# A change to a kernel

A Trainium2 kernel in raw Bass. Each change is traced through the code before it is run; then its result is given, and at the end why.

## The inputs

From the reference program:

~~~python
D_MODEL = 1024
BATCH = 1
SEQ = 256
DEPTH = 2
N_MEM = 256
MLA_HEADS = 4
MLA_Q_RANK = 256
MLA_KV_RANK = 128
MLA_NOPE_DIM = 64
MLA_ROPE_DIM = 32
MLA_V_DIM = 64
FOX_HEADS = 6
FOX_HEAD_DIM = 64
FOX_GATE_BIAS_MEAN = 3.0
DIL_HEADS = 6
DIL_HEAD_DIM = 64
DILATED_PAIRS = ((128, 1), (512, 4), (2048, 16))
D_MIX = MLA_HEADS * MLA_V_DIM + FOX_HEADS * FOX_HEAD_DIM + DIL_HEADS * DIL_HEAD_DIM
IN_SPLITS = (MLA_Q_RANK, MLA_KV_RANK, MLA_ROPE_DIM,
             3 * FOX_HEADS * FOX_HEAD_DIM, FOX_HEADS,
             3 * DIL_HEADS * DIL_HEAD_DIM)
IN_COLS = sum(IN_SPLITS)
XATTN_HEADS = 4
N_EXPERTS = 16
N_GROUPS = 4
EXPERTS_PER_GROUP = N_EXPERTS // N_GROUPS
TOP_K = 2
D_EXPERT = 256
ROPE_THETA = 10000.0
Q_BLOCK = 128
DIL_BLOCK = 64
NORM_EPS = 1e-5
NEG_INF = -1e30
DEEPNORM_ALPHA = (2 * DEPTH) ** 0.25
DEEPNORM_BETA = (8 * DEPTH) ** -0.25
kernel_name = "hybrid_mla_fox_dilated_moe_deepnorm"
~~~

The reference program's inputs, by name, type and shape:

~~~text
x: float32 [1, 256, 1024]
mem: float32 [1, 256, 1024]
positions: int32 [1, 256]
w_in: float32 [2, 1024, 2726]
b_forget: float32 [2, 6]
mla_q_gain: float32 [2, 256]
mla_kv_gain: float32 [2, 128]
mla_w_uq: float32 [2, 256, 384]
mla_w_ukv: float32 [2, 128, 512]
w_mix_out: float32 [2, 1024, 1024]
ln_mix_g: float32 [2, 1024]
ln_mix_b: float32 [2, 1024]
xattn_w_q: float32 [2, 1024, 1024]
xattn_w_kv: float32 [2, 1024, 2048]
xattn_w_o: float32 [2, 1024, 1024]
ln_mem_g: float32 [2, 1024]
ln_mem_b: float32 [2, 1024]
router_w: float32 [1024, 16]
router_bias: float32 [16]
expert_w_gate: float32 [2, 16, 1024, 256]
expert_w_up: float32 [2, 16, 1024, 256]
expert_w_down: float32 [2, 16, 256, 1024]
ln_ffn_g: float32 [2, 1024]
ln_ffn_b: float32 [2, 1024]
~~~

## The kernel

This version passes the check below. Parts that the changes do not touch are left out, as marked.

~~~python
from contextlib import ExitStack
import numpy as np
import concourse.bass as bass
from concourse import mybir
F32 = mybir.dt.float32
F32R = mybir.dt.float32r
I32 = mybir.dt.int32
ALU = mybir.AluOpType
ACT = mybir.ActivationFunctionType
AX = mybir.AxisListType.X
P = 128
MLA_H, FOX_H, DIL_H, X_H = 4, 6, 6, 4
HD = 64
ROPE = 32
MLA_D, FOX_D, DIL_D = 96, 66, 64
QR, KVR = 256, 128
NE, NG, EPG, DE = 16, 4, 4, 256
# ... lines 18 to 21 left out
RAW = 12
SPL = 4
TURNED, VALUED = 3, 4
class Signal:
    def __init__(self, sem, per, ahead=0):
        self.sem, self.per, self.ahead = sem, per, ahead
    def at(self, layer, count):
        return layer * self.per + (self.ahead + count)
# ... lines 30 to 49 left out
def build(nc, x, mem, positions, w_in, b_forget, mla_q_gain, mla_kv_gain, mla_w_uq, mla_w_ukv, w_mix_out,
          ln_mix_g, ln_mix_b, xattn_w_q, xattn_w_kv, xattn_w_o, ln_mem_g, ln_mem_b, router_w, router_bias,
          expert_w_gate, expert_w_up, expert_w_down, ln_ffn_g, ln_ffn_b, out):
    _, T, DM = x.shape
    L = w_in.shape[0]
    TT = T // P
    KC = DM // P
    assert TT == 2 and KC == 8 and mem.shape[1] == T
    ALPHA = float((2 * L) ** 0.25)
    HEADS = MLA_H + FOX_H + DIL_H
# ... lines 60 to 69 left out
    index = {key: i for i, key in enumerate(stream)}
# ... lines 71 to 86 left out
    def lo_at(i):
        return RAW + i + 1
    def out_of_ring(i):
        return stream[i][1] == "MH0" or stream[i][1:] in (("U0", 0), ("U0", 1))
# ... lines 91 to 97 stand in the diff
    used_at = {i: n for n, i in enumerate(sorted(range(len(stream)), key=when_used))}
    def free_at(i):
        return SPL + used_at[i] + 1
    ring = [i for i in range(len(stream)) if not out_of_ring(i)]
    turn_of = {i: n for n, i in enumerate(ring)}
# ... lines 103 to 107 left out
    with ExitStack() as ctx:
        base = -(-nc.sbuf_base // 64) * 64
        place = [base]
        def sb(name, shape, dt=F32, at=None):
            size = int(np.prod(shape[1:])) * 4
            size = -(-size // 64) * 64
            if at is None:
                at = place[0]
                place[0] += size
            return nc.alloc_sbuf_tensor_at(name, shape, dt, offset=at), at + size
        raw, _ = sb("raw", [P, RAW, 1024])
        w_split, _ = sb("w_split", [P, 2, SPL, 1024], F32R)
        w_hi, w_lo = w_split[:, 0, :, :], w_split[:, 1, :, :]
        xs, _ = sb("xs", [P, TT, DM])
        xT_at = place[0]
        xT_hi, _ = sb("xT_hi", [P, KC, T], F32R)
        xT_lo, _ = sb("xT_lo", [P, KC, T], F32R)
        memT_hi, _ = sb("memT_hi", [P, KC, T], F32R)
        memT_lo, _ = sb("memT_lo", [P, KC, T], F32R)
        gb, _ = sb("gb", [P, 2, DM])
        ident, _ = sb("ident", [P, P])
# ... lines 129 to 132 left out
        ones, _ = sb("ones", [P, P], F32R)
# ... lines 134 to 141 left out
        st, _ = sb("st", [P, 8, 4])
# ... lines 143 to 148 left out
        earlier, _ = sb("earlier", [P, EPG, EPG])
# ... lines 150 to 172 left out
        kv_work = place[0]
        kTx, _ = sb("kTx", [P, KC, T])
        vx, _ = sb("vx", [P, TT, DM])
        head_work = place[0]
# ... lines 177 to 185 left out
        scaled, e6 = sb("scaled", [P, TT, DM], at=head_work + 4 * DM)
# ... lines 187 to 200 left out
        assert m6 <= m3
        junk_end, n1 = sb("junk_end", [P, DM], at=work)
        scaled_end, n2 = sb("scaled_end", [P, TT, DM], at=n1)
        assert n2 <= m2
# ... lines 205 to 210 stand in the diff
        silu, m3a = sb("silu", [P, 2, DE], at=m2a)
        aT_hi, m4a = sb("aT_hi", [P, 2, 2, P], F32R, at=m3a)
        aT_lo, m5a = sb("aT_lo", [P, 2, 2, P], F32R, at=m4a)
        rt, m6a = sb("rt", [P, 16, TT * NE], at=m5a)
        assert m6a <= xT_end
        ov_up, o1 = sb("ov_up", [P, KC, 2 * DE], at=work)
# ... lines 217 to 236 left out
        bank = [ctx.enter_context(nc.psum_tensor(f"bank{i}", [P, 512], F32)) for i in range(8)]
# ... lines 238 to 240 left out
        def signal(name, per, ahead=0):
            return Signal(sem(name), per, ahead)
# ... lines 243 to 265 left out
        def job_done(l, name):
            if name in turning:
                return turned.sem, turned.at(l, turning.index(name) + 1)
            return split_free, free_at(index[l, name, last_of[name]])
        def banks(l, name):
            return [bank[2 * pair[l][name]], bank[2 * pair[l][name] + 1]]
        early_kept = signal("early_kept", 1)
        keys_moved = signal("keys_moved", 1, 1)
        raw_in = [sem(f"raw_in{i}") for i in range(RAW)]
        hi_ready = sem("hi_ready")
        lo_ready = sem("lo_ready")
        split_free = sem("split_free")
        turned = signal("turned", 7)
        job_a = signal("job_a", evac_a[0][-1])
        job_v = signal("job_v", evac_v[0][-1])
        x_ready = signal("x_ready", 6, 2)
        ln_nmean = signal("ln_nmean", 6)
# ... lines 283 to 287 left out
        x_half = signal("x_half", 1)
# ... lines 289 to 293 left out
        ln_scaled = signal("ln_scaled", 6)
# ... lines 295 to 308 left out
        o_done = signal("o_done", HEADS + X_H)
        o_hi = signal("o_hi", HEADS // 2 + X_H)
        o_lo = signal("o_lo", HEADS // 2 + X_H)
        rms_step = signal("rms_step", 2)
        fz_v = signal("fz_v", 2)
# ... lines 314 to 321 stand in the diff
        ranked = signal("ranked", 2)
        sel_ready = signal("sel_ready", TT)
        gs_done = signal("gs_done", 1)
        gs_ready = signal("gs_ready", 1)
        xg_done = signal("xg_done", KC)
        xg_a = signal("xg_a", KC)
# ... lines 328 to 340 left out
        ov_in = [sem(f"ov_in{l}") for l in range(L)]
# ... lines 342 to 369 left out
        feat = lambda w: w.rearrange("(k p) n -> p k n", p=P)
# ... lines 371 to 406 left out
        def _(sp):
            def tokens(t):
                sp.dma_start(xs[:, t, :], x[0][t * P:(t + 1) * P, :]).then_inc(x_in[t], 16)
            tokens(0)
            def load(i):
                sp.wait_ge(lo_ready, lo_at(i - RAW))
                for dst, src in pieces_of(i):
                    sp.dma_start(dst, src).then_inc(raw_in[i % RAW], 16)
            def pieces_of(i):
                l, name, j = stream[i]
                slot = i % RAW
# ... lines 418 to 433 left out
                if name in ("MH0", "MH1"):
                    c0 = 0 if name == "MH0" else 256
                    return [(row.rearrange("p (k n) -> p k n", k=4), feat(xattn_w_kv[l])[:, 4 * j:4 * j + 4, c0:c0 + 256])]
                src, c0 = {"MK0": (xattn_w_kv, 0), "MK1": (xattn_w_kv, 512), "ME1": (xattn_w_kv, 512), "MV0": (xattn_w_kv, 1024),
                           "MV1": (xattn_w_kv, 1536), "WO0": (w_mix_out, 0), "WO1": (w_mix_out, 512),
                           "XQ0": (xattn_w_q, 0), "XQ1": (xattn_w_q, 512), "XO0": (xattn_w_o, 0),
                           "XO1": (xattn_w_o, 512)}[name]
# ... lines 441 to 446 stand in the diff
                    sp.dma_start(pos_i[:, :], positions[0].rearrange("(t p) -> p t", p=P),
                                 allow_slow_non_contiguous=True).then_inc(pos_in, 16)
                    sp.dma_start(mem_tok[:, :, :], mem[0].rearrange("(t p) d -> p t d", p=P)).then_inc(mem_in, 16)
            sp.wait_ge(x_ready.sem, x_ready.at(L - 1, 5))
            sp.dma_start(out[0][0:P, :], xs[:, 0, :]).then_inc(out_sent, 16)
            sp.wait_ge(end_half.sem, end_half.at(L - 1, 1))
            sp.dma_start(out[0][P:2 * P, 0:DM // 2], xs[:, 1, 0:DM // 2]).then_inc(out_sent, 16)
            sp.wait_ge(x_ready.sem, x_ready.at(L - 1, 6))
            sp.dma_start(out[0][P:2 * P, DM // 2:DM], xs[:, 1, DM // 2:DM]).then_inc(out_sent, 16)
            sp.wait_ge(out_sent, 48)
# ... lines 457 to 462 left out
        def split_hi(act, i):
            w = width(i)
            act.wait_ge(raw_in[i % RAW], landed_value[i])
            if i in turn_of:
                act.wait_ge(split_free, slot_freed(i))
            nc.scalar.activation(halves_of(i)[0][:, 0:w], raw[:, i % RAW, 0:w], ACT.Copy).then_inc(hi_ready, 1)
        def split_lo(dve, i):
            w = width(i)
            dve.wait_ge(hi_ready, hi_at(i))
            hi, lo = halves_of(i)
            nc.vector.tensor_tensor(lo[:, 0:w], raw[:, i % RAW, 0:w], hi[:, 0:w].bitcast(F32), ALU.subtract).then_inc(lo_ready, 1)
# ... lines 474 to 478 left out
        def _(pool):
            nc.gpsimd.memset(ident[:, :], 0.0).then_inc(ident_in, 1)
# ... lines 481 to 498 left out
            nc.gpsimd.memset(nmean[:, :], -1.0 / DM).then_inc(const_pool, 1)
# ... lines 500 to 516 left out
                def step(ins):
                    ins.then_inc(const_pool, 1)
                    steps[0] += 1
                    pool.wait_ge(const_pool, steps[0])
# ... lines 521 to 536 left out
            def rotate(l, dst, src, n_heads, half, step, n0):
# ... lines 538 to 540 left out
                x1, x2 = src[:, :, :, 0:half], src[:, :, :, half:2 * half]
# ... lines 542 to 545 left out
                nc.gpsimd.tensor_tensor(t[0], x1, c_, ALU.mult).then_inc(rope_step.sem, 1)
                nc.gpsimd.tensor_tensor(t[1], x2, s_, ALU.mult).then_inc(rope_step.sem, 1)
                nc.gpsimd.tensor_tensor(t[2], x1, s_, ALU.mult).then_inc(rope_step.sem, 1)
                nc.gpsimd.tensor_tensor(t[3], x2, c_, ALU.mult).then_inc(rope_step.sem, 1)
                pool.wait_ge(rope_step.sem, rope_step.at(l, n0 + 4))
                nc.gpsimd.tensor_tensor(dst[:, :, :, 0:half], t[0], t[1], ALU.subtract).then_inc(rope_step.sem, 1)
                nc.gpsimd.tensor_tensor(dst[:, :, :, half:2 * half], t[2], t[3], ALU.add).then_inc(rope_step.sem, 1)
            def norm(l, n, g_dram, b_dram):
                pool.wait_ge(x_ready.sem, x_ready.at(l, 2 * n))
# ... lines 555 to 568 left out
            pool.wait_ge(raw_in[index[0, "FV", 1] % RAW], landed_value[index[0, "FV", 1]])
            pool.nop().then_inc(paused_p, 1)
            small(0)
            pool.dma_start(rbias[:, :], router_bias.rearrange("(a n) -> a n", a=1).to_broadcast([P, NE])).then_inc(bias_in, 16)
            pool.wait_ge(mem_in, 16)
            for l in range(L):
# ... lines 575 to 579 left out
                pool.wait_ge(job_a.sem, job_a.at(l, evac_a[l][job["A"]]))
                pool.nop().then_inc(paused_p, 1)
                sq = sm1[:, 0:2, :]
                nc.gpsimd.tensor_scalar(sq, sq, 1.0, EPS, ALU.mult, ALU.add).then_inc(rms_step.sem, 1)
# ... lines 584 to 590 left out
                pool.wait_ge(job_a.sem, job_a.at(l, evac_a[l][job["UQ"]]))
                rotate(l, mq[:, :, :, HD:HD + ROPE], mq[:, :, :, HD:HD + ROPE], MLA_H, 16, 2, 6)
                for t in range(TT):
                    nc.gpsimd.tensor_copy(mk[:, t, :, HD:HD + ROPE],
                                          kf[:, t, 0:ROPE].unsqueeze(1).to_broadcast([P, MLA_H, ROPE]))\
                        .then_inc(rope_step.sem, 1)
                if l == 0:
                    dilated_masks()
                for n, (name, q) in enumerate((("DQ", dq), ("DK", dk))):
                    pool.wait_ge(job_a.sem, job_a.at(l, evac_a[l][job[name]]))
# ... lines 601 to 606 stand in the diff
                with pool.If(over > 0):
                    pool.wait_ge(split_free, free_at(index[l, f"D{NE - 1}", 1]))
                    pool.nop().then_inc(paused_p, 1)
                    with pool.Fori(0, EPG) as e:
# ... lines 611 to 615 left out
                        pool.dma_start(ov_down[:, :, :], feat(expert_w_down[l].rearrange("(g e) k n -> g e k n", g=NG)[which][e])).then_inc(ov_in[l], 16)
        @block.scalar
        def _(act):
# ... lines 619 to 628 left out
            def wait_job(l, name):
                act.wait_ge(*job_done(l, name))
            def turn_x(l, name, t):
                wait_job(l, name)
                for h, b in enumerate(banks(l, name)):
                    nc.scalar.activation(xT_hi[:, 4 * h:4 * h + 4, t * P:(t + 1) * P],
                                         b[:, :].rearrange("p (k m) -> p k m", k=4), ACT.Copy).then_inc(job_a.sem, 1)
            def turn_later(l):
                for h, b in enumerate(banks(l, "XT1")):
# ... lines 638 to 641 left out
                    nc.scalar.activation(xT_hi[:, 4 * h:4 * h + 4, P:2 * P],
                                         b[:, :].rearrange("p (k m) -> p k m", k=4), ACT.Copy).then_inc(job_a.sem, 1)
            def keep_tokens(l, t):
                act.wait_ge(x_ready.sem, x_ready.at(l, TT + t + 1))
                nc.scalar.activation(xs_hi[:, t, :], xs[:, t, :], ACT.Copy).then_inc(xs_a.sem, 1)
            def copy_job(l, name, dst, w):
                wait_job(l, name)
                for t, b in enumerate(banks(l, name)):
                    nc.scalar.activation(dst(t), w(b), ACT.Copy).then_inc(job_a.sem, 1)
# ... lines 651 to 659 left out
            def evac_pT(l, h):
                act.wait_ge(pt_done.sem, pt_done.at(l, h + 1))
                act.wait_ge(o_done.sem, o_done.at(l, h - 1))
                nc.scalar.activation(turned_of(h), B_PT[:, 0:3 * P], ACT.Copy).then_inc(pT_ready.sem, 1)
            def exps(l, h):
# ... lines 665 to 668 left out
                for t in range(TT):
                    if h < HEADS:
                        act.wait_ge(s_masked.sem, s_masked.at(l, 2 * h + t + 1))
                        sl = slice(0, P) if t == 0 else slice(P, 3 * P)
                        src, scale = probs_of(h)[:, sl], -1.0
                    else:
                        sl = slice(t * T, (t + 1) * T)
                        src, scale = score_bank(h)[:, sl], 1.0 / 16.0
# ... lines 677 to 679 left out
            def evac_o(l, h):
                if h < HEADS:
                    n = h // 2
                    act.wait_ge(o_done.sem, o_done.at(l, h + 1))
# ... lines 684 to 739 left out
            for l in range(L):
# ... lines 741 to 752 left out
                for t, b in enumerate(banks(l, "A")):
                    for g, (c0, n) in enumerate(((0, QR), (QR, KVR))):
                        nc.scalar.activation(junk[:, t * 512 + c0:t * 512 + c0 + n], b[:, c0:c0 + n], ACT.Square,
                                             scale=float(n) ** -0.5, accum_out=sm1[:, g, t:t + 1]).then_inc(job_a.sem, 1)
# ... lines 757 to 785 left out
                nc.scalar.activation(st[:, 7, 1:2], mhalf[:, 0:1], ACT.Exp).then_inc(warmed, 1)
                for i in turns[l][1]:
                    split_hi(act, i)
                for s in range(HEADS + VALUED):
# ... lines 790 to 799 left out
                    if l and index[l, "MH1", 1] in turns[l][s]:
                        wait_job(l, "MH1")
                        for u in range(2):
                            nc.scalar.activation(kTx[:, 2 + u, :], banks(l, "MH1")[0][:, u * T:(u + 1) * T], ACT.Copy)\
                                .then_inc(job_a.sem, 1)
# ... lines 805 to 860 left out
                ahead(ACT.Exp, 3)
                for h, b in enumerate(banks(l, "XT1c")):
                    if h == 0:
                        act.wait_ge(half_turned.sem, half_turned.at(l, 1))
                    else:
# ... lines 866 to 877 stand in the diff
                    nc.scalar.activation(kept[:, :, :], bank[7][:, :].rearrange("p (c t) -> p c t", c=2), ACT.Copy)\
                        .then_inc(early_kept.sem, 1)
                for i in range(u + 1, u + 4):
                    split_hi(act, i)
                for f in range(KC):
# ... lines 883 to 920 left out
        def _(dve):
# ... lines 922 to 926 left out
            dve.nop().then_inc(lo_ready, RAW)
# ... lines 928 to 950 left out
            def constants():
# ... lines 952 to 954 left out
                nc.vector.tensor_copy(ones[:, :], ones_f[:, :]).then_inc(fp_tables, 1)
# ... lines 956 to 965 left out
            def wait_job(l, name):
                dve.wait_ge(*job_done(l, name))
            def turn_x(l, name, t):
                for h in range(2):
                    turn_half(l, name, t, h)
# ... lines 971 to 982 left out
            def softmax_max(l, h):
                dve.wait_ge(s_done.sem, s_done.at(l, h + 1))
                if h < HEADS:
# ... lines 986 to 989 left out
                    scale = float(MLA_D if h < MLA_H else HD) ** -0.5
                    for t in range(TT):
                        sl = slice(0, P) if t == 0 else slice(P, 3 * P)
                        nc.vector.tensor_tensor_reduce(probs_of(h)[:, sl], score_bank(h)[:, sl], mask[:, P - P * t:2 * P], -scale, 3e38,
                                                       ALU.add, ALU.min, nmx[:, h, t:t + 1]).then_inc(s_masked.sem, 1)
# ... lines 995 to 1000 left out
            def softmax_norm(l, h):
                dve.wait_ge(e_ready.sem, e_ready.at(l, 2 * h + 2))
                if MLA_H + FOX_H <= h < HEADS:
                    dve.nop().then_inc(paused_v, 1)
                    k = h - MLA_H - FOX_H
                    for t in range(TT):
                        sl = slice(0, P) if t == 0 else slice(P, 3 * P)
                        nc.vector.tensor_tensor_reduce(probs_of(h)[:, sl], probs_of(h)[:, sl], dilcount[:, P - P * t:2 * P], 1.0, 0.0,
                                                       ALU.mult, ALU.add, sm[:, h, t:t + 1]).then_inc(counted.sem, 1)
# ... lines 1010 to 1016 left out
            def evac_pT(l, h):
# ... lines 1018 to 1020 left out
                if h >= 2:
                    dve.wait_ge(o_done.sem, o_done.at(l, HEADS if h == HEADS + 1 else h - 1))
                w = 3 * P if h < HEADS else 4 * P
                nc.vector.tensor_copy(turned_of(h), B_PT[:, 0:w]).then_inc(pT_ready.sem, 1)
            def evac_o(l, h):
                n_ = h // 2 if h < HEADS else h - HEADS // 2
                dve.wait_ge(o_hi.sem, o_hi.at(l, n_ + 1))
# ... lines 1028 to 1034 left out
            def add(l, n_, t, h, product, signal_):
                half = xs[:, t, 512 * h:512 * h + 512]
                nc.vector.scalar_tensor_tensor(half, half, ALPHA, product, ALU.mult, ALU.add,
                                               accum_out=st[:, 2 * n_ + t, 2 * h:2 * h + 1]).then_inc(signal_.sem, 1)
            def mean(l, n_, t):
                k = 2 * n_ + t
                nc.vector.tensor_scalar(st[:, k, 1:2], st[:, k, 0:1], st[:, k, 2:3], -1.0 / DM, ALU.add, ALU.mult)\
                    .then_inc(ln_nmean.sem, 1)
# ... lines 1043 to 1049 left out
                add(l, 1, t, 1, banks(l, "XO1")[t][:, :], tile_added)
# ... lines 1051 to 1058 left out
            def add_experts(l, t):
                for h in range(2):
                    dve.wait_ge(summed.sem, summed.at(l, 2 * t + h + 1))
                    add(l, 2, t, h, bank[2 * t + h][:, :], acc_read)
                dve.wait_ge(acc_read.sem, acc_read.at(l, 2 * t + 2))
                mean(l, 2, t)
            def scale(l, n_, t):
                k = 2 * n_ + t
                dve.wait_ge(gb_in.sem, gb_in.at(l, 32 * (n_ + 1)))
# ... lines 1068 to 1073 stand in the diff
                                               ALU.mult, ALU.add).then_inc(signal_.sem, 1)
            def factors(l, n_, t):
                dve.wait_ge(ln_scaled.sem, ln_scaled.at(l, 2 * n_ + t + 1))
                if n_ == 0:
                    dve.wait_ge(ln_rstd.sem, ln_rstd.at(l, t + 1))
                    return
                k = 2 * n_ + t
                dve.wait_ge(ln_std.sem, ln_std.at(l, k - 1))
                nc.vector.reciprocal(st[:, k, 3:4], st[:, k, 3:4]).then_inc(ln_inv.sem, 1)
                dve.wait_ge(ln_inv.sem, ln_inv.at(l, k - 1))
# ... lines 1084 to 1086 left out
            def norm_halves(l, n_, t, first):
                factors(l, n_, t)
                norm_part(l, n_, t, slice(0, DM // 2), first)
                norm_part(l, n_, t, slice(DM // 2, DM), x_ready)
            R = [rt[:, i, :] for i in range(16)]
# ... lines 1092 to 1099 left out
            def stepper(l):
                def step(*together):
                    for ins in together:
                        ins.then_inc(route.sem, 1)
                        q[0] += 1
                    dve.wait_ge(route.sem, route.at(l, q[0]))
                return step
            def router_groups(l):
                q[0] = 0
                step = stepper(l)
# ... lines 1110 to 1116 stand in the diff
                                             rbias[:, :].unsqueeze(1).to_broadcast([P, TT, NE]), ALU.add))
                four = R[3].rearrange("p (g i) -> p g i", i=EPG)
                first, second = four[:, :, 0:EPG:2], four[:, :, 1:EPG:2]
                more, both = (R[i][:, 0:2 * TT * NG].rearrange("p (g i) -> p g i", i=2) for i in (4, 5))
                across, within, score = (G4(R[i]) for i in (6, 7, 8))
# ... lines 1122 to 1173 left out
            def full_group(l):
                dve.wait_ge(counted_over.sem, counted_over.at(l, 1))
                nc.vector.scalar_tensor_tensor(fl[:, NG:2 * NG], iota[:, 0:NG], -1.0, fl[:, 0:NG], ALU.add, ALU.mult).then_inc(counted_over.sem, 1)
                dve.wait_ge(counted_over.sem, counted_over.at(l, 2))
                nc.vector.tensor_reduce(fl[:, 2 * NG:2 * NG + 2], fl[:, 0:2 * NG].rearrange("p (a g) -> p a g", a=2),
                                        AX, ALU.add).then_inc(counted_over.sem, 1)
                dve.wait_ge(counted_over.sem, counted_over.at(l, 3))
                nc.vector.tensor_copy(flag[0:1, 0:2], fl[0:1, 2 * NG:2 * NG + 2]).then_inc(flag_ready.sem, 3)
            def act_of(l, e, par):
                dve.wait_ge(silu_ready.sem, silu_ready.at(l, e + 1))
                nc.vector.scalar_tensor_tensor(act_a[:, par, :], silu[:, par, :], gs[:, e:e + 1],
                                               bank[par][:, DE:2 * DE], ALU.mult, ALU.mult).then_inc(a_ready.sem, 1)
# ... lines 1186 to 1234 left out
            for l in range(L):
# ... lines 1236 to 1365 left out
                scale(l, 1, 0)
                norm_x(l, 1, 0)
                for j in range(2):
                    split_lo(dve, index[l, "RT", j])
                if l + 1 < L:
                    split_lo(dve, index[l + 1, "MH0", 1])
# ... lines 1372 to 1383 stand in the diff
                place_tokens(l, 1)
                over_full(l)
# ... lines 1386 to 1391 stand in the diff
                    nc.vector.tensor_tensor(xg_lo[:, f, :, :].rearrange("p g s -> p (g s)"), bank[XG_BANKS[f]][:, :],
                                            xg_hi[:, f, :, :].rearrange("p g s -> p (g s)").bitcast(F32), ALU.subtract)\
                        .then_inc(xg_v.sem, 1)
# ... lines 1395 to 1437 left out
        def _(pe):
# ... lines 1439 to 1447 left out
            pe.nop().then_inc(split_free, SPL)
            pe.nop().then_inc(ov_used.sem, 1)
            pe.nop().then_inc(keys_moved.sem, 1)
            pe.nop().then_inc(x_ready.sem, 2)
# ... lines 1452 to 1455 left out
            def ready(l, name):
                n = job[name]
                if jobs[n][1]:
                    pe.wait_ge(job_a.sem, job_a.at(l, evac_a[l][n]))
                if jobs[n][2]:
                    pe.wait_ge(job_v.sem, job_v.at(l, evac_v[l][n]))
            def open_job(l, name):
                before = held_by(l, name)
                if before:
                    ready(l, before)
# ... lines 1466 to 1468 left out
            def by_tile(l):
                open_job(l, "A")
                parts = {}
                for t, b in enumerate(banks(l, "A")):
                    last_half = evac_v[l][job[f"XT{t}"]]
                    pe.wait_ge(job_v.sem, job_v.at(l, last_half - 1))
                    for j in range(4):
# ... lines 1476 to 1486 left out
                        if t == TT - 1:
                            ins.then_inc(split_free, 1)
            def rows(l, name, j, xhl, w, chunks=None, per=2):
# ... lines 1490 to 1493 left out
                for k in range(per):
                    kc = per * j + k
# ... lines 1496 to 1499 left out
                ins.then_inc(split_free, 1)
            def columns(l, name, j, xhl):
# ... lines 1502 to 1504 left out
                for k in range(2):
                    kc = 2 * j + k
                    r = tuple(v[:, kc, :] for v in xhl)
                    for cb in range(4):
                        lhs = tuple(v[:, k * 512 + cb * P:k * 512 + (cb + 1) * P] for v in parts)
                        ins = product(banks(l, name)[cb // 2][:, (cb % 2) * T:(cb % 2 + 1) * T], lhs, r,
                                      kc == 0 and cb % 2 == 0, kc == KC - 1 and cb % 2 == 1, shared=True)
                ins.then_inc(split_free, 1)
            xT, memT, mixT, latT = (xT_hi, xT_lo), (memT_hi, memT_lo), (mixT_hi, mixT_lo), (latT_hi, latT_lo)
            KINDS = {"MK0": (columns, memT), "MK1": (columns, memT), "ME1": (columns, memT), "XQ0": (columns, xT), "XQ1": (columns, xT),
# ... lines 1515 to 1529 stand in the diff
                if name == "MH1":
                    if j == 0:
                        open_job(l, name)
                    half_columns(l, name, j, banks(l, name)[0])
# ... lines 1534 to 1536 left out
                if name == "XO0":
                    pe.wait_ge(o_lo.sem, o_lo.at(l, HEADS // 2 + j + 1))
                if name in KINDS:
                    f, *args = KINDS[name]
# ... lines 1541 to 1546 stand in the diff
                for f in range(KC):
                    ins = nc.tensor.transpose(banks(l, name)[f // 4][:, (f % 4) * P:(f % 4 + 1) * P],
                                              xs[:, t, f * P:(f + 1) * P], ident[:, :])
                ins.then_inc(turned.sem, 1)
            def high_first(l, name, turned_by):
                open_job(l, name)
                w_parts = sub_in(index[l, name, 0])
                for t_ in turned_by:
                    pe.wait_ge(job_a.sem, job_a.at(l, evac_a[l][job[t_]]))
                for high in (True, False):
# ... lines 1557 to 1559 left out
                    for kc in range(2):
                        for cb in range(4):
                            o = banks(l, name)[cb // 2][:, (cb % 2) * T:(cb % 2 + 1) * T]
                            hi, lo = (v[:, kc * 512 + cb * P:kc * 512 + (cb + 1) * P] for v in w_parts)
                            if high:
                                nc.tensor.matmul(o, hi, xT_hi[:, kc, :], start=kc == 0 and cb % 2 == 0, stop=False,
                                                 skip_group_check=True)
                                nc.tensor.matmul(o, lo, xT_hi[:, kc, :], start=False, stop=False, skip_group_check=True)
                            else:
                                ins = nc.tensor.matmul(o, hi, xT_lo[:, kc, :], start=False, stop=False,
                                                       skip_group_check=True)
                ins.then_inc(split_free, 1)
            def keep_busy(n):
                for _ in range(n):
                    nc.tensor.matmul(bank[7][:, :], ones[:, :], memT_hi[:, 0:2, :].rearrange("p k t -> p (k t)"),
                                     start=True, stop=True)
# ... lines 1576 to 1653 left out
            def head_values(l, h):
# ... lines 1655 to 1659 left out
                if h < HEADS:
# ... lines 1661 to 1668 left out
                    ins.then_inc(o_done.sem, 2)
                else:
# ... lines 1671 to 1677 left out
                    ins.then_inc(o_done.sem, 1)
            def experts_up(l, e, js):
                for j in js:
# ... lines 1681 to 1683 left out
                    for k in range(2):
                        kc = 2 * j + k
# ... lines 1686 to 1688 left out
                    ins.then_inc(split_free, 1)
# ... lines 1690 to 1695 left out
            def experts_down(l, e):
                par, first, last = e % 2, e % EPG == 0, e % EPG == EPG - 1
                pe.wait_ge(aT_v.sem, aT_v.at(l, e + 1))
                for c_ in range(2):
# ... lines 1700 to 1706 left out
                    ins.then_inc(split_free, 1)
            def expert_turn(l, e):
# ... lines 1709 to 1711 left out
                experts_up(l, e + 1, (1,))
                turn_a(l, e, e % 2)
                experts_up(l, e + 1, (2, 3))
# ... lines 1715 to 1723 stand in the diff
                        ins = nc.tensor.matmul(bank[4 + t][:, 0:NG], (ones if s < t else upto)[:, :],
                                               ing_r[:, s * NG:(s + 1) * NG], start=s == 0, stop=s == t)
                    if t == 0:
                        ins.then_inc(ranked.sem, 1)
                for s in range(TT):
                    ins = nc.tensor.matmul(bank[5][:, NG:2 * NG], ones[:, :], ing_r[:, s * NG:(s + 1) * NG],
# ... lines 1730 to 1753 left out
            def place_gates(l):
                pe.wait_ge(route.sem, route.at(l, route.per))
# ... lines 1756 to 1779 left out
            def first_groups(l):
                scatter(l, 0, range(2))
                pe.wait_ge(y_v.sem, y_v.at(l, 2))
                for h in range(2):
                    if h:
                        pe.wait_ge(aT_v.sem, aT_v.at(l, NE))
                    sum_up(l, 1, 0, h, y_hi)
            def last_down(l):
                e = NE - 1
                pe.wait_ge(aT_v.sem, aT_v.at(l, e + 1))
                for h in range(2):
                    for c_ in range(2):
# ... lines 1792 to 1795 left out
                        if h == 1:
                            ins.then_inc(split_free, 1)
# ... lines 1798 to 1851 left out
            for l in range(L):
# ... lines 1853 to 1901 left out
                ins.then_inc(turned.sem, 1)
# ... lines 1903 to 1956 left out
                for t, b in enumerate(banks(l, "XO1")):
                    for j in range(4):
                        if t == 0:
                            out_parts[j] = sub_in(index[l, "XO1", j])
                        for k in range(2):
                            kc = 2 * j + k
                            lhs = tuple(v[:, kc, t * P:(t + 1) * P] for v in mixT)
                            r = tuple(v[:, k * 512:(k + 1) * 512] for v in out_parts[j])
                            ins = product(b[:, :], lhs, r, kc == 0, kc == KC - 1)
# ... lines 1966 to 2009 stand in the diff
                gather(l)
                experts_up(l, 0, range(4))
                turn_sel(l)
                for e in range(NE - 1):
# ... lines 2014 to 2041 left out
~~~

## The check

Each version is built for the chip and then run in the instruction-level simulator with its race detector on. The run must end, and the outputs must be finite and agree with the reference within bounds. A version can fail by a data race, a semaphore race, a deadlock, NaN or inf, wrong values, a read of memory that it has not written, or a refusal by the build. The simulator fills memory that was never written with NaN and refuses most reads of bytes that still belong to an earlier tile.

## Change 1, to the kernel above

~~~diff
--- before.py
+++ after.py
@@ -91,7 +91,7 @@
     def when_used(i):
         l, name, j = stream[i]
         if (name, j) == ("MH0", 0):
-            return index[l - 1, "RT", 0] - 0.5
+            return index[l - 1, "RT", 1] + 0.5
         if name == "U0" and j < 2:
             return index[l, "U0", 2] - 0.5 + 0.1 * j
         return i
@@ -205,6 +205,11 @@
         xs_hi, x1 = sb("xs_hi", [P, TT, DM], F32R, at=m3)
         xs_lo, x2 = sb("xs_lo", [P, TT, DM], F32R, at=x1)
         assert x2 <= m4
+        router_k, y1 = sb("router_k", [P, KC, NE], at=x1)
+        shift_k, y2 = sb("shift_k", [P, KC], at=y1)
+        logit, y3 = sb("logit", [P, TT * NE], at=y2)
+        shift, y4 = sb("shift", [P, NE], at=y3)
+        assert y4 <= head_work and x1 >= kv_work + 8192
         xT_end = xT_at + 4 * 2 * KC * T
         selT, m1a = sb("selT", [P, NG, T], F32R, at=xT_at)
         act_a, m2a = sb("act_a", [P, 2, DE], at=m1a)
@@ -314,8 +319,13 @@
         fz_a = signal("fz_a", 2)
         aug = signal("aug", 2)
         rope_step = signal("rope_step", 26)
-        route = signal("route", 31)
-        group_at = 14
+        route = signal("route", 30)
+        group_at = 13
+        shift_in = signal("shift_in", 32)
+        shift_summed = signal("shift_summed", 4)
+        scaled_half = signal("scaled_half", 1)
+        first_scored = signal("first_scored", 1)
+        logit_v = signal("logit_v", 1 + 2 * TT)
         counted_over = signal("counted_over", 3)
         xs_a = signal("xs_a", TT)
         xs_v = signal("xs_v", TT)
@@ -441,6 +451,12 @@
                 return [(row.rearrange("p (k n) -> p k n", k=2), feat(src[l])[:, 2 * j:2 * j + 2, c0:c0 + 512])]
             for i in range(len(stream)):
                 load(i)
+                for l in range(L):
+                    if i == index[l, "XO1", 2] + RAW:
+                        sp.wait_ge(o_done.sem, o_done.at(l, HEADS + X_H))
+                        sp.dma_start(router_k[:, :, :], feat(router_w)).then_inc(shift_in.sem, 16)
+                        sp.dma_start(shift_k[:, :], ln_mem_b[l].rearrange("(k p) -> p k", p=P),
+                                     allow_slow_non_contiguous=True).then_inc(shift_in.sem, 16)
                 if i == index[0, "A", 2]:
                     tokens(1)
                 if i == index[0, "FV", 3]:
@@ -601,6 +617,14 @@
                     rotate(l, q[:, :, :, :], q[:, :, :, :], DIL_H, 32, 1, 14 + 6 * n)
                 deviation(l)
                 norm(l, 1, ln_mem_g, ln_mem_b)
+                pool.wait_ge(shift_in.sem, shift_in.at(l, 32))
+                nc.gpsimd.tensor_tensor(router_k[:, :, :], router_k[:, :, :],
+                                        shift_k[:, :].unsqueeze(2).to_broadcast([P, KC, NE]), ALU.mult)\
+                    .then_inc(shift_summed.sem, 1)
+                for n_, k in enumerate((4, 2, 1)):
+                    pool.wait_ge(shift_summed.sem, shift_summed.at(l, n_ + 1))
+                    nc.gpsimd.tensor_tensor(router_k[:, 0:k, :], router_k[:, 0:k, :], router_k[:, k:2 * k, :], ALU.add)\
+                        .then_inc(shift_summed.sem, 1)
                 norm(l, 2, ln_ffn_g, ln_ffn_b)
                 over = overflow(pool, l, paused_p)
                 which = pool.value_load(flag[0:1, 1:2], min_val=0, max_val=NG - 1)
@@ -866,12 +890,11 @@
                         wait_job(l, "XT1c")
                     nc.scalar.activation(xT_hi[:, 4 * h:4 * h + 4, P:2 * P],
                                          b[:, :].rearrange("p (k m) -> p k m", k=4), ACT.Copy).then_inc(job_a.sem, 1)
+                wait_job(l, "RT")
+                act.wait_ge(logit_v.sem, logit_v.at(l, 1 + 2 * TT))
+                nc.scalar.activation(rt[:, 0, :], logit[:, :], ACT.Exp, scale=-1.0).then_inc(job_a.sem, 1)
+                keep_tokens(l, 1)
                 split_hi(act, u)
-                wait_job(l, "RT")
-                nc.scalar.activation(rt[:, 0::15, :].rearrange("p a (t e) -> p t a e", t=TT),
-                                     banks(l, "RT")[0][:, 0:TT * P].rearrange("p (t a e) -> p t a e", t=TT, a=2)[:, :, :, 0:NE],
-                                     ACT.Exp, scale=-1.0).then_inc(job_a.sem, 1)
-                keep_tokens(l, 1)
                 nc.scalar.activation(st[:, 7, 0:1], mhalf[:, 0:1], ACT.Silu).then_inc(warmed, 1)
                 if l + 1 < L:
                     wait_job(l + 1, "MH0")
@@ -1068,6 +1091,19 @@
                 dve.wait_ge(ln_nmean.sem, ln_nmean.at(l, k + 1))
                 nc.vector.scalar_tensor_tensor(scaled_of(n_)[:, t, :], xs[:, t, :], st[:, k, 1:2], gb[:, 0, :],
                                                ALU.add, ALU.mult).then_inc(ln_scaled.sem, 1)
+            def scale_part(l, t, c, signal_):
+                k = 2 + t
+                dve.wait_ge(ln_nmean.sem, ln_nmean.at(l, k + 1))
+                nc.vector.scalar_tensor_tensor(scaled[:, t, c], xs[:, t, c], st[:, k, 1:2], gb[:, 0, c], ALU.add, ALU.mult)\
+                    .then_inc(signal_.sem, 1)
+            def logits_of(l, t):
+                lg = banks(l, "RT")[t]
+                z, rstd = logit[:, t * NE:(t + 1) * NE], st[:, 2 + t, 3:4]
+                nc.vector.scalar_tensor_tensor(z, lg[:, 0:NE], rstd, shift[:, :], ALU.mult, ALU.add)\
+                    .then_inc(logit_v.sem, 1)
+                dve.wait_ge(logit_v.sem, logit_v.at(l, 2 * t + 2))
+                nc.vector.scalar_tensor_tensor(z, lg[:, 64:64 + NE], rstd, z, ALU.mult, ALU.add)\
+                    .then_inc(logit_v.sem, 1)
             def norm_part(l, n_, t, c, signal_):
                 k = 2 * n_ + t
                 nc.vector.scalar_tensor_tensor(xs[:, t, c], scaled_of(n_)[:, t, c], st[:, k, 3:4], gb[:, 1, c],
@@ -1110,7 +1146,6 @@
                 if l == 0:
                     dve.wait_ge(bias_in, 16)
                 dve.wait_ge(job_a.sem, job_a.at(l, evac_a[l][job["RT"]]))
-                step(nc.vector.tensor_tensor(R[0], R[0], R[15], ALU.mult))
                 step(nc.vector.tensor_scalar(R[1], R[0], 1.0, None, ALU.add))
                 step(nc.vector.reciprocal(R[2], R[1]))
                 step(nc.vector.tensor_tensor(by_tile(R[3], NE), by_tile(R[2], NE),
@@ -1372,12 +1407,20 @@
                 turn_half(l, "XT0c", 0, 0)
                 wait_job(l, "XO1")
                 add_tile(l, 1)
-                scale(l, 1, 1)
-                norm_halves(l, 1, 1, x_half)
+                scale_part(l, 1, slice(0, DM // 2), scaled_half)
+                scale_part(l, 1, slice(DM // 2, DM), ln_scaled)
                 turn_half(l, "XT0c", 0, 1)
                 turn_x(l, "XT1c", 1)
+                dve.wait_ge(first_scored.sem, first_scored.at(l, 1))
+                nc.vector.tensor_copy(shift[:, :], banks(l, "RT")[0][:, P:P + NE]).then_inc(logit_v.sem, 1)
+                dve.wait_ge(logit_v.sem, logit_v.at(l, 1))
+                logits_of(l, 0)
+                factors(l, 1, 1)
+                norm_part(l, 1, 1, slice(0, DM // 2), x_half)
+                wait_job(l, "RT")
+                logits_of(l, 1)
+                norm_part(l, 1, 1, slice(DM // 2, DM), x_ready)
                 u = index[l, "U0", 2]
-                split_lo(dve, u)
                 router_groups(l)
                 place_tokens(l, 0)
                 choose(l, 0)
@@ -1386,6 +1429,7 @@
                 low_tokens(l, 0)
                 choose(l, 1)
                 low_tokens(l, 1)
+                split_lo(dve, u)
                 split_lo(dve, u + 1)
                 for f in range(KC):
                     dve.wait_ge(xg_a.sem, xg_a.at(l, f + 1))
@@ -1515,15 +1559,16 @@
                      "MV0": (rows, memT, 512), "MV1": (rows, memT, 512), "WO0": (rows, mixT, 512),
                      "WO1": (rows, mixT, 512), "XO0": (rows, mixT, 512), "XO1": (rows, mixT, 512),
                      "A": (rows, xT, A_W)}
-            def half_columns(l, name, j, b):
+            def half_columns(l, name, j, b, ks=range(4)):
                 parts = sub_in(index[l, name, j])
-                for k in range(4):
+                for k in ks:
                     kc = 4 * j + k
                     r = tuple(v[:, kc, :] for v in memT)
                     for cb in range(2):
                         lhs = tuple(v[:, k * T + cb * P:k * T + (cb + 1) * P] for v in parts)
                         ins = product(b[:, cb * T:(cb + 1) * T], lhs, r, kc == 0 and cb == 0, kc == KC - 1 and cb == 1, shared=True)
-                ins.then_inc(split_free, 1)
+                if 3 in ks:
+                    ins.then_inc(split_free, 1)
                 return ins
             def gemm(i):
                 l, name, j = stream[i]
@@ -1541,6 +1586,13 @@
                     f(l, name, j, *args)
                 else:
                     rows(l, name, j, xT, cols[name][1])
+            def turn_scaled(l):
+                pe.wait_ge(ln_scaled.sem, ln_scaled.at(l, 3))
+                open_job(l, "XT0c")
+                for f in range(KC):
+                    ins = nc.tensor.transpose(banks(l, "XT0c")[f // 4][:, (f % 4) * P:(f % 4 + 1) * P],
+                                              scaled[:, 0, f * P:(f + 1) * P], ident[:, :])
+                ins.then_inc(turned.sem, 1)
             def turn_x(l, name, t, count):
                 pe.wait_ge(x_ready.sem, x_ready.at(l, count))
                 open_job(l, name)
@@ -1715,9 +1767,10 @@
                 experts_down(l, e)
             def gather(l):
                 if l + 1 < L:
+                    half_columns(l + 1, "MH0", 0, bank[7], range(3, 4))
                     half_columns(l + 1, "MH0", 1, bank[7])
                 else:
-                    keep_busy(11)
+                    keep_busy(13)
                 pe.wait_ge(route.sem, route.at(l, group_at))
                 for t in range(TT):
                     for s in range(t + 1):
@@ -1966,44 +2019,46 @@
                         if t == 1:
                             ins.then_inc(split_free, 1)
                         if t == 1 and j == 2:
-                            turn_x(l, "XT0c", 0, 3)
+                            turn_scaled(l)
                     if t == 0:
                         ins.then_inc(tile_done.sem, 1)
                 open_job(l, "RT")
                 for j in range(2):
                     sub_in(index[l, "RT", j])
-                logits = banks(l, "RT")[0]
+                logits = banks(l, "RT")
                 def score_tokens(t, h, name):
                     chunks = range(4 * h, 4 * h + 4)
                     slot = slot_of(index[l, "RT", h])
-                    o = P * t
                     pe.wait_ge(job_a.sem, job_a.at(l, evac_a[l][job[name]] - 1 + h))
                     for kc in chunks:
                         c = slice((kc % 4) * NE, (kc % 4) * NE + 64)
-                        nc.tensor.matmul(logits[:, o:o + P], xT_hi[:, kc, t * P:(t + 1) * P], w_split[:, :, slot, c],
-                                         start=t == 0 and kc == 0, stop=False, skip_group_check=True)
+                        nc.tensor.matmul(logits[t][:, 0:P], xT_hi[:, kc, t * P:(t + 1) * P], w_split[:, :, slot, c],
+                                         start=kc == 0, stop=False, skip_group_check=True)
                     pe.wait_ge(job_v.sem, job_v.at(l, evac_v[l][job[name]] - 1 + h))
                     for kc in chunks:
                         c = slice((kc % 4) * NE, (kc % 4) * NE + 64)
-                        ins = nc.tensor.matmul(logits[:, o:o + 64], xT_lo[:, kc, t * P:(t + 1) * P], w_hi[:, slot, c],
-                                               start=False, stop=t == TT - 1 and kc == KC - 1, skip_group_check=True)
+                        ins = nc.tensor.matmul(logits[t][:, 0:64], xT_lo[:, kc, t * P:(t + 1) * P], w_hi[:, slot, c],
+                                               start=False, stop=kc == KC - 1, skip_group_check=True)
                     return ins
                 score_tokens(0, 0, "XT0c")
+                pe.wait_ge(shift_summed.sem, shift_summed.at(l, 4))
+                nc.tensor.matmul(logits[0][:, P:P + NE], ones[:, :].bitcast(F32), router_k[:, 0, :],
+                                 start=False, stop=False, skip_group_check=True)
                 if l + 1 < L:
-                    half_columns(l + 1, "MH0", 0, bank[7])
+                    half_columns(l + 1, "MH0", 0, bank[7], range(3))
                 else:
-                    keep_busy(10)
-                pe.wait_ge(x_half.sem, x_half.at(l, 1))
+                    keep_busy(4)
+                pe.wait_ge(scaled_half.sem, scaled_half.at(l, 1))
                 pe.wait_ge(tile_added.sem, tile_added.at(l, TT))
                 for f in range(KC):
                     if f == KC // 2:
-                        pe.wait_ge(x_ready.sem, x_ready.at(l, 4))
+                        pe.wait_ge(ln_scaled.sem, ln_scaled.at(l, 4))
                     ins = nc.tensor.transpose(banks(l, "XT1c")[f // 4][:, (f % 4) * P:(f % 4 + 1) * P],
-                                              xs[:, 1, f * P:(f + 1) * P], ident[:, :])
+                                              scaled[:, 1, f * P:(f + 1) * P], ident[:, :])
                     if f == KC // 2 - 1:
                         ins.then_inc(half_turned.sem, 1)
                 ins.then_inc(turned.sem, 1)
-                score_tokens(0, 1, "XT0c")
+                score_tokens(0, 1, "XT0c").then_inc(first_scored.sem, 1)
                 for h in range(2):
                     ins = score_tokens(1, h, "XT1c")
                 ins.then_inc(split_free, 2)
~~~

### Trace

1. The hunks, in diff order.
- `when_used`: the key of ("MH0", 0) moves behind RT 1.
- SBUF: `router_k`, `shift_k`, `logit` and `shift` overlay `xs_lo` from x1.
- Signals: `route` 31→30, `group_at` 14→13, and five new ones.
- SP: two DMAs after load XO1,2+RAW.
- Pool: product and tree sum in `router_k`, between the two norms.
- ACT: the exp reads `logit`; `keep_tokens(l, 1)` comes before `split_hi(u)`.
- DVE: `scale_part`, `logits_of`, one route step removed, a new order, `split_lo(u)` later.
- PE: MH0 part 0 is split 3+1, the transposes read `scaled`, logits use both RT banks, and a shift matmul is added.

2. Algebra. Before, the router saw ((x+nm)·g)·rstd + b. Now it sees S=(x+nm)·g, and `logits_of` forms rstd·(S@W)+shift. Does shift equal b@W? `router_k[p,k,n]` times `shift_k[p,k]` uses feature k·128+p on both sides. The tree k=4,2,1 folds the 8 chunks into chunk 0, and ones.T @ chunk 0 sums the 128 partitions into every row. It does. W_hi columns are 0:16 and W_lo columns 64:80 of each bank, as in the old `(t a e)` view, so the sum is complete.

3. Pool counts. The product brings `shift_summed` to 1. The additions wait for 1, 2 and 3 and bring it to 4; PE waits for 4. Every read-after-write has its wait. `shift_in` takes 16+16 and Pool waits for 32; at layer 1 the target is 64. Can layer 1's DMAs meet layer 0's wait? They follow layer 1's `o_done`, long after PE consumed layer 0's `shift_summed` 4. No.

4. DMA overlay. kTx and vx are 8192 bytes each from kv_work, and head_work is kv_work+16384. The assertion `x1 >= kv_work + 8192` and `y4 <= head_work` puts the new 768 bytes (512+64+128+64) in vx. SP waits for `o_done` HEADS+X_H, the last value product, so vx is no longer read. The next writer is `xs_lo` in `low_tokens(l, 0)`, on DVE after `router_groups`, which waited for ACT's exp, which waited for `logit_v` 5. PE's read of `router_k` precedes `first_scored`, for which DVE waited. The overlay closes on both sides.

5. PSUM bits. Bank `logits[0]` is started at kc=0, which clears the whole 2 KiB bank. The first matmuls write columns 0:128. The shift matmul, `start=False`, meets clear bits in 128:144 and overwrites, as the Trainium skill's PSUM page states. No later start falls in that bank; t=1 starts in `logits[1]`. Operands are F32 by F32 through the bitcast.

6. DVE reads of `logits[0]`. `first_scored` sits on the last matmul of `score_tokens(0, 1)`, and matmuls complete in program order per the Trainium skill's TensorE page. PE then writes `logits[1]` while DVE reads `logits[0]`: different banks. For `logits[1]`, DVE waits for job RT, the `split_free` count that comes with the increment of 2.

7. Does the second RT bank belong to someone else? `open_job(l, "RT")` waits for the pair's holder. Bank 7 carries MH0 or `keep_busy` at that moment; were RT's pair 3, its second bank would be 7 and t=1 would start over MH0. The pair assignment is in left-out lines, so the printed lines do not decide this.

8. `logit_v`: shift copy 1, token 0 gives 2 and 3, token 1 gives 4 and 5. The second operation waits for 2t+2, i.e. 2 and 4, each its own first operation. ACT waits for 1+2·2=5. rstd of token 0 comes from `norm_x(l, 1, 0)`; rstd of token 1 comes from `factors(l, 1, 1)`, which precedes `logits_of(l, 1)`. In each operation one input is PSUM and one SBUF, which is legal.

9. `split_free` order. PE now gives RT 2, then MH0,0 (only with k=3 in ks), then MH0,1, then U0. The key RT1+0.5 ranks MH0,0 behind RT,1 and before the next stream index, in agreement. `half_columns` with range(3) increments nothing. Start is at kc 0 only, so k=3 in `gather` continues the bank 7 sum. Whether MH0,0's out-of-ring place stays untouched until then lies in left-out lines.

10. Scaling. `scale_part` drops the `gb_in` wait, but `scale(l, 1, 0)` made it earlier on DVE. `ln_scaled` still counts one for token 1, from the second half; PE waits for `scaled_half` and `ln_scaled` 4 before the halves. Token 0's transposes wait for `ln_scaled` 3. `norm_part` writes xs, no longer what PE reads, and only reads `scaled`. Pool's `norm(l, 2)` waits for `x_ready` 4, after both reads of `gb[:, 1]`.

11. Deadlock? DVE waits for `first_scored`; PE needs `ln_scaled` 4, the XT0c evacuations and `shift_summed` 4. DVE has issued scaling and turning before; Pool needs only SP, which needs the XO1,2 split and `o_done`. DVE's wait for RT needs ACT's XT1c evacuation, issued before ACT's own wait. `keep_tokens(l, 1)` waits for `x_ready` 4, given by DVE after `logits_of(l, 1)`. `split_lo(u)` after `low_tokens(l, 1)` follows ACT's `split_hi(u)`, and PE needs U0,2 only after `gather`, whose waits on DVE are met by instructions ahead of it. No cycle.

12. Route count: one step removed before the group point, 31→30 and 14→13. ACT writes `rt[:, 0, :]` over the xT area only after RT is finished. R[15] is no longer input to the printed first steps.

13. Weighing. No printed line shows a fault. The riskiest new access is token 1's logits in RT's second bank, closed as far as visible by `open_job(l, "RT")`; next is the vx overlay, closed by the `o_done` wait. The forecast is a pass, with the pair assignment and MH0's place as the remaining doubt.

Verdict before the run: it passes the check (chance of passing: 69 in 100).

### Result

The version passed the check. It also gave the right result on a Trainium2 chip.

## Why change 1 passed

A near version failed with a data race:

~~~text
PsumBankConflict: PSUM bank conflict (core 0): DVE READ(bank4) and the earlier PE WRITE(bank4) both use PSUM bank 4, partitions 0-31, and nothing orders them: the earlier instruction is PE instruction #1362 and engine DVE is only synchronized with PE instructions through #1358.
Prior Instruction I-6819 :  PE Matmult out=[dt.float32@bank4_set+128:[[512, 128], [1, 128]]] in=[dt.float32r@w_split_50_set+2096:[[8192, 128], [4096, 2], [1, 64]], dt.float32r@xT_hi_52_set+896:[[2048, 128], [1, 128]]] start_tensor_calc=False stop_tensor_calc=False tile_size=(128, 128) tile_position=(0, 0) 
[cut]
~~~

From that version to this one:

~~~diff
--- before.py
+++ after.py
@@ -1098,10 +1098,10 @@
                     .then_inc(signal_.sem, 1)
             def logits_of(l, t):
-                lg, o = banks(l, "RT")[0], P * t
+                lg = banks(l, "RT")[t]
                 z, rstd = logit[:, t * NE:(t + 1) * NE], st[:, 2 + t, 3:4]
-                nc.vector.scalar_tensor_tensor(z, lg[:, o:o + NE], rstd, shift[:, :], ALU.mult, ALU.add)\
+                nc.vector.scalar_tensor_tensor(z, lg[:, 0:NE], rstd, shift[:, :], ALU.mult, ALU.add)\
                     .then_inc(logit_v.sem, 1)
                 dve.wait_ge(logit_v.sem, logit_v.at(l, 2 * t + 2))
-                nc.vector.scalar_tensor_tensor(z, lg[:, o + 64:o + 64 + NE], rstd, z, ALU.mult, ALU.add)\
+                nc.vector.scalar_tensor_tensor(z, lg[:, 64:64 + NE], rstd, z, ALU.mult, ALU.add)\
                     .then_inc(logit_v.sem, 1)
             def norm_part(l, n_, t, c, signal_):
@@ -1413,5 +1413,5 @@
                 turn_x(l, "XT1c", 1)
                 dve.wait_ge(first_scored.sem, first_scored.at(l, 1))
-                nc.vector.tensor_copy(shift[:, :], banks(l, "RT")[0][:, TT * P:TT * P + NE]).then_inc(logit_v.sem, 1)
+                nc.vector.tensor_copy(shift[:, :], banks(l, "RT")[0][:, P:P + NE]).then_inc(logit_v.sem, 1)
                 dve.wait_ge(logit_v.sem, logit_v.at(l, 1))
                 logits_of(l, 0)
@@ -2026,23 +2026,22 @@
                 for j in range(2):
                     sub_in(index[l, "RT", j])
-                logits = banks(l, "RT")[0]
+                logits = banks(l, "RT")
                 def score_tokens(t, h, name):
                     chunks = range(4 * h, 4 * h + 4)
                     slot = slot_of(index[l, "RT", h])
-                    o = P * t
                     pe.wait_ge(job_a.sem, job_a.at(l, evac_a[l][job[name]] - 1 + h))
                     for kc in chunks:
                         c = slice((kc % 4) * NE, (kc % 4) * NE + 64)
-                        nc.tensor.matmul(logits[:, o:o + P], xT_hi[:, kc, t * P:(t + 1) * P], w_split[:, :, slot, c],
-                                         start=t == 0 and kc == 0, stop=False, skip_group_check=True)
+                        nc.tensor.matmul(logits[t][:, 0:P], xT_hi[:, kc, t * P:(t + 1) * P], w_split[:, :, slot, c],
+                                         start=kc == 0, stop=False, skip_group_check=True)
                     pe.wait_ge(job_v.sem, job_v.at(l, evac_v[l][job[name]] - 1 + h))
                     for kc in chunks:
                         c = slice((kc % 4) * NE, (kc % 4) * NE + 64)
-                        ins = nc.tensor.matmul(logits[:, o:o + 64], xT_lo[:, kc, t * P:(t + 1) * P], w_hi[:, slot, c],
-                                               start=False, stop=t == TT - 1 and kc == KC - 1, skip_group_check=True)
+                        ins = nc.tensor.matmul(logits[t][:, 0:64], xT_lo[:, kc, t * P:(t + 1) * P], w_hi[:, slot, c],
+                                               start=False, stop=kc == KC - 1, skip_group_check=True)
                     return ins
                 score_tokens(0, 0, "XT0c")
                 pe.wait_ge(shift_summed.sem, shift_summed.at(l, 4))
-                nc.tensor.matmul(logits[:, TT * P:TT * P + NE], ones[:, :].bitcast(F32), router_k[:, 0, :],
+                nc.tensor.matmul(logits[0][:, P:P + NE], ones[:, :].bitcast(F32), router_k[:, 0, :],
                                  start=False, stop=False, skip_group_check=True)
                 if l + 1 < L:
~~~

The easiest place to break is the DVE read of token 0's logits while PE scores token 1. After `first_scored`, DVE copies `shift` and runs `logits_of(l, 0)` on `banks(l, "RT")[0]`. Nothing makes PE wait for these reads before `score_tokens(1, 0, "XT1c")`; its own waits are for the XT1c evacuations by ACT and by DVE, and DVE issues its own before the reads. The line that keeps this right is `logits[t][:, 0:P]`: token 1 is written to the other bank, and DVE reads that bank only after `wait_job(l, "RT")`.

The near version wrote `logits[:, o:o + P]` with `o = P * t` in one bank. The message's PE output starts at element 128, so t=1. Its `xT_hi` offset of 896 is 3·256+128, so kc=3 of token 1. DVE was synchronized through #1358, and #1362 is four matmuls later, which fits the kc 0 to 3 high matmuls after the `first_scored` one. The DVE reader is not named; it is likely the `shift` copy or one of the two operations of `logits_of(l, 0)`.

The columns were disjoint, but the deciding rule counts banks: the message and the Trainium skill's PSUM page both forbid two engines in one bank and quadrant without an order. With a bank per token, `start=kc == 0` clears only that token's bank, and the shift sum fits at `P:P + NE` of `logits[0]`.

The trace in hindsight. The forecast was right. Step 6 decided it: DVE reads `logits[0]` while PE writes `logits[1]`. Step 11 says "Pool needs only SP"; the product also stands behind `norm(l, 1, ...)`, which waits for `x_ready.at(l, 2)`. That closes no cycle. Step 13 called the pair assignment and the vx overlay riskier than the bank split that step 6 had already found. Step 7's doubt and step 9's about MH0's place rested on left-out lines; the simulator and chip passes settle both for this version. In the near run the first RT bank was 4, so by `bank[2 * pair[l][name] + 1]` its partner was 5, not 7, in that layer. Token 0's rstd in step 8 rests on the left-out body of `norm_x`.

To carry over. When a change lets VectorE read one part of a matmul result while TensorE still computes another part, check that the parts lie in different PSUM banks (or quadrants) or that a wait orders them; disjoint columns are not enough.
